# A change to a kernel

A Trainium2 kernel in Tile. Each change is traced through the code before it is run; then its result is given, and at the end why.

## The inputs

From the reference program:

~~~python
D_MODEL = 1024
BATCH = 1
SEQ = 1024
DEPTH = 1
DEC_BATCH = 8
DEC_SEQ = 8
PAST_LEN = 256
PAGE_SIZE = 128
GDN_HEADS = 4
GDN_DK = 128
GDN_DV = 128
GDN_QKV = GDN_HEADS * (2 * GDN_DK + GDN_DV)
CONV_W = 4
GDN_CHUNK = 64
NSA_HEADS = 8
NSA_KV_HEADS = 2
NSA_HD = 64
NSA_REP = NSA_HEADS // NSA_KV_HEADS
CMP_LEN = 32
CMP_STRIDE = 16
SEL_BLOCK = 64
N_SEL = 16
WINDOW = 512
Q_BLOCK = 128
SAMPLE_Q_BLOCK = 1
NSA_KV_W = 2 * NSA_KV_HEADS * NSA_HD
MIX_W = GDN_HEADS * GDN_DV + NSA_HEADS * NSA_HD
D_FF = (8 * D_MODEL + 3 * 256 - 1) // (3 * 256) * 256
IN_SIZES = (GDN_QKV, GDN_HEADS, GDN_HEADS, GDN_HEADS * GDN_DV,
            NSA_HEADS * NSA_HD, NSA_KV_W, NSA_KV_W, NSA_KV_W, 3 * NSA_HEADS)
IN_SPLITS = tuple(int(s) for s in np.cumsum(IN_SIZES)[:-1])
N_IN = sum(IN_SIZES)
NEG_INF = -1e30
FORCE_BONUS = 1e4
EPS = 1e-6
kernel_name = "hybrid_gdn_nsa_decode_step"
~~~

The reference program's inputs, by name, type and shape:

~~~text
x_prompt: float32 [1, 1024, 1024]
x_sample: float32 [8, 8, 1024]
cache_cmp_kv: float32 [1, 20, 128, 2, 2, 64]
cache_slc_kv: float32 [1, 20, 128, 2, 2, 64]
page_table: int32 [8, 2]
cache_win_kv: float32 [1, 8, 256, 2, 2, 64]
state_gdn: float32 [1, 8, 4, 128, 128]
state_conv: float32 [1, 8, 3, 1536]
norm_mix: float32 [1, 1024]
w_in: float32 [1, 1024, 3360]
conv_w: float32 [1, 4, 1536]
gdn_a_log: float32 [1, 4]
gdn_dt_bias: float32 [1, 4]
gdn_norm: float32 [1, 128]
nsa_cmp_w: float32 [1, 32, 2, 64, 64]
nsa_cmp_pe: float32 [1, 32, 2, 64]
nsa_norm: float32 [1, 64]
w_out: float32 [1, 1024, 1024]
norm_ffn: float32 [1, 1024]
w_ffn_in: float32 [1, 1024, 5632]
w_ffn_out: float32 [1, 2816, 1024]
norm_final: float32 [1024]
~~~

## The kernel

This version passes the check below. Parts that the changes do not touch are left out, as marked.

~~~python
from contextlib import ExitStack
import concourse.bass as bass
import concourse.tile as tile
from concourse import mybir
from concourse._compat import with_exitstack
from concourse.masks import make_identity
F32 = mybir.dt.float32
F32R = mybir.dt.float32r
I32 = mybir.dt.int32
BF16 = mybir.dt.bfloat16
AF = mybir.ActivationFunctionType
OP = mybir.AluOpType
PSUM = bass.MemoryType.PSUM
DRAM = bass.MemoryType.DRAM
D = 1024
T = 1024
NSEQ, TS = 8, 8
NS = NSEQ * TS
N_IN = 3360
D_FF = 2816
NFF = D_FF // 128
EPS = 1e-6
NEG = -1e30
C_QKV, C_BA, C_GATE, C_NQ, C_CMP, C_SLC, C_WIN, C_NG = 0, 1536, 1544, 2056, 2568, 2824, 3080, 3336
# ... lines 25 to 31 stand in the diff
class Piece:
    def __init__(self, name, t0, nt, samples):
        self.name, self.t0, self.nt, self.samples = name, t0, nt, samples
        self.np = nt * 128
        self.n = self.np + (NS if samples else 0)
        k = -(-self.n // 512)
        self.sub = self.n // k
        self.subs = [(i * self.sub, self.sub) for i in range(k)]
        self.tiles = [(t, i * 128, 128) for i, t in enumerate(range(t0, t0 + nt))]
        if samples:
            self.tiles.append((8, self.np, NS))
class Filler:
    def __init__(self, tc, main):
        self.gens, self.left = [], 0.0
        self.tc, self.main, self.on = tc, main, False
    def add(self, gen):
        self.gens.append(gen)
        return gen
    def run(self, us):
        self.left += us
        while self.left > 0 and self.gens:
            self._step()
        self.left = min(self.left, 0.0)
    def drain(self, gen=None):
        while self.gens and (gen is None or gen in self.gens):
            self._step()
    def _step(self):
        self.on = True
        try:
            self.left -= next(self.gens[0])
        except StopIteration:
            self.gens.pop(0)
        self.on = False
@with_exitstack
def hybrid_step(ctx, tc, I, O, NA=4, dbg=None, upto=99, F=()):
    nc = tc.nc
    A = Piece("a", 0, NA, False)
    B = Piece("b", NA, 8 - NA, True)
    def dram(name, shape):
        if dbg is not None and name in dbg:
# ... lines 72 to 74 left out
    consts = ctx.enter_context(tc.tile_pool(name="consts", bufs=1))
    wpool = ctx.enter_context(tc.tile_pool(name="wpool", bufs=1))
    small = ctx.enter_context(tc.tile_pool(name="small", bufs=1))
# ... lines 78 to 80 left out
    main = []
    def note(ins):
        if not fl.on:
            main.append(ins.ins)
    def mm(*a, **k):
        if fl.on and LOW:
# ... lines 87 to 92 left out
    fl = Filler(tc, main)
    FS = dict(F)
    def fill(us, kind="x"):
        fl.run(us * FS.get(kind, 1.0))
# ... lines 97 to 110 left out
    def rsqrt(out, ss, scale, eps, n, tag="rs"):
        t = small.tile([128, 16], F32, name="rs_t", tag=tag, bufs=1 if tag == "rsd" else 4)
        p = ss.shape[0]
        nc.vector.tensor_scalar(t[0:p, 0:n], ss, scale, eps, op0=OP.mult, op1=OP.add)
        nc.gpsimd.tensor_tensor(out, t[0:p, 0:n], mhalf[0:p, 0:n], op=OP.pow)
    def load_w(parts, nk, n, name):
# ... lines 117 to 120 left out
        nc.scalar.activation(hi, raw, AF.Copy)
# ... lines 122 to 124 left out
    def split(hi, lo, src):
        nc.scalar.activation(hi, src, AF.Copy)
# ... lines 127 to 144 left out
    def x_rows(t, c0=0, c1=D):
        if t < 8:
            return I["x_prompt"][0, t * 128:(t + 1) * 128, c0:c1]
        return I["x_sample"].rearrange("s t c -> (s t) c")[:, c0:c1]
    def sumsq(src, ss, m, width):
        scr = small.tile([128, width], F32, name="sq", tag=f"sq{width}", bufs=1)
        nc.scalar.activation(scr[0:m], src, AF.Square, accum_out=ss)
    def norm_T(xt, m, gb, hi, lo, c0, out, dump, ps=pd, st=None, ss=None):
        if ss is None:
            ss = small.tile([128, 1], F32, name="n_ss", tag="n_ss", bufs=2)
            nc.scalar.activation(dump[0:m], xt[0:m], AF.Square, accum_out=ss[0:m])
        r = small.tile([128, 1], F32, name="n_r", tag="n_r", bufs=2)
        rsqrt(r[0:m], ss[0:m], 1.0 / D, EPS, 1, "rsd")
        nc.vector.scalar_tensor_tensor(out[0:m], xt[0:m], r[0:m], gb[0:m], op0=OP.mult, op1=OP.mult)
        for q in range(2):
            if ps is pf:
                fill(1.2, "h")
            pt = ps(name="pt")
            for k in range(4):
                tp(pt[:, k * m:k * m + m], out[0:m, (4 * q + k) * 128:(4 * q + k + 1) * 128],
                                    ident[0:m, 0:m])
            v = pt[:, 0:4 * m].rearrange("p (k m) -> p k m", k=4)
            split(hi[:, 4 * q:4 * q + 4, c0:c0 + m], lo[:, 4 * q:4 * q + 4, c0:c0 + m], v)
        if st is not None and m == NS:
            beside(st, hi[:, :, c0:c0 + m], lo[:, :, c0:c0 + m])
# ... lines 170 to 173 left out
    def make_hT(P, pool, xpool, dpool, tag, bufs):
        hi = pool.tile([128, 8, P.n], F32R, name="hT", tag="hT", bufs=1)
        lo = pool.tile([128, 8, P.n], F32R, name="lT", tag="lT", bufs=1)
        st = pool.tile([128, 8, 2 * NS], F32R, name="sT", tag="sT", bufs=1) if P.samples else None
        for t, c0, m in P.tiles:
            xt = xpool.tile([128, D], F32, name="xt", tag=tag, bufs=bufs)
            nc.sync.dma_start(xt[0:m], x_rows(t))
            if not gb0:
                gb0.append(bcast_row(I["norm_mix"], "gb", small, "gb"))
            dump = dpool.tile([128, D], BF16, name="dump", tag="dump", bufs=1)
            norm_T(xt, m, gb0[0], hi, lo, c0, xt, dump, pf if P is B else pd, st)
        return hi, lo, st
    def right(name):
        return tc.alloc_tile_pool(name=name, bufs=1, side="right", reuse_waits="tile")
    hb, ha, hs = right("hb"), right("ha"), right("hs")
    gb0 = []
    x0 = tc.alloc_tile_pool(name="x0", bufs=1, reuse_waits="tile")
    hT = make_hT(A, ha, x0, x0, "x0", XB)
# ... lines 192 to 199 left out
    nc.gpsimd.affine_select(ramp, ramp, pattern=[[-1, 1024]], compare_op=OP.is_ge, fill=NEG,
# ... lines 201 to 203 left out
    nc.gpsimd.affine_select(wramp, wramp, pattern=[[1, 640]], compare_op=OP.is_gt, fill=NEG,
# ... lines 205 to 207 left out
    nc.vector.tensor_scalar(cramp, cramp, 15.5, None, op0=OP.add)
    nc.gpsimd.affine_select(cramp, cramp, pattern=[[-16, 120]], compare_op=OP.is_ge, fill=NEG,
# ... lines 210 to 221 left out
    nc.gpsimd.affine_select(neg, neg, pattern=[[-1, 128]], compare_op=OP.is_ge, fill=NEG,
# ... lines 223 to 225 left out
    nc.gpsimd.affine_select(negT, negT, pattern=[[1, 128]], compare_op=OP.is_ge, fill=NEG,
# ... lines 227 to 235 left out
    nc.gpsimd.affine_select(neg_s.rearrange("p (s t) -> p s t", t=TS),
                            neg[0:NS, 0:NS].rearrange("p (s t) -> p s t", t=TS),
                            pattern=[[TS, NSEQ], [0, TS]], compare_op=OP.is_ge, fill=NEG,
                            base=TS - 1, channel_multiplier=-1)
    neg_sT = consts.tile([NS, NS], F32, name="neg_sT")
    nc.gpsimd.affine_select(neg_sT.rearrange("p (s t) -> p s t", t=TS),
                            negT[0:NS, 0:NS].rearrange("p (s t) -> p s t", t=TS),
                            pattern=[[-TS, NSEQ], [0, TS]], compare_op=OP.is_ge, fill=NEG,
# ... lines 244 to 263 left out
    for i in range(2):
        cw_row = small.tile([4, 768], F32, name="cw_row", tag="xn", bufs=2)
# ... lines 266 to 289 left out
    kvm = tc.alloc_tile_pool(name="kvm", bufs=1)
# ... lines 291 to 299 left out
    gg, dcs, eds, egs, bes = (kvm.tile([128, 9, 4], F32, name=n) for n in ("gg", "dcs", "eds", "egs", "bes"))
# ... lines 301 to 309 left out
    def kv_rows(br, t, n=1):
# ... lines 311 to 315 left out
    def in_proj(P, hT, pool, pool1):
        hi, lo, st_ = hT
        w_in = I["w_in"][0]
        def feature(c0, evac):
            w = [load_w([(w_in[512 * k:512 * k + 512, c0:c0 + 128], 0)], 4, 128, "wi") for k in range(2)]
            for s0, ns in P.subs:
                acc = pd()
                for k in range(8):
                    wh, wl = w[k // 4]
                    mm3(acc[:, 0:ns], wh[:, k % 4], wl[:, k % 4], hi[:, k, s0:s0 + ns], lo[:, k, s0:s0 + ns],
                        k == 0, k == 7)
                    if k == 7:
                        evac(s0, ns, acc)
                    yield pe_us(3 * ns)
        def token(parts, n, evac):
            w = [load_w([(w_in[256 * k:256 * k + 256, c0:c0 + m], c) for c0, m, c in parts], 2, n, "wt")
                 for k in range(4)]
            for t, c0, m in P.tiles:
                acc = pd()
                for k in range(8):
# ... lines 336 to 338 left out
                    else:
                        rows(acc, n, hi[:, k, c0:c0 + m], lo[:, k, c0:c0 + m], wh[:, k % 2], wl[:, k % 2],
                             k == 0, k == 7)
                    if k == 7:
                        if m == NS:
                            s = pool.tile([NS, 288], F32, name="srow", tag="srow", bufs=1)
                            nc.scalar.activation(s[:, 0:n], acc[NS:2 * NS, 0:n], AF.Copy)
                            nc.vector.tensor_tensor(s[:, 0:n], acc[0:NS, 0:n], s[:, 0:n], op=OP.add)
                            acc = s
                        evac(t, c0, m, acc)
                    yield pe_us((2 if m == NS else 3) * n)
        def evac_small(t, c0, m, acc):
            kv_evac("w", t, m, acc)
            nc.scalar.activation(sm[0:m, t], acc[0:m, 256:288], AF.Copy)
        def kv_evac(br, t, m, acc):
            if t == 8:
                st = Vn[br]
                nc.scalar.activation(st, acc[0:m, 0:256], AF.Copy)
# ... lines 357 to 367 left out
            nc.scalar.activation(st, acc[:, 0:256], AF.Copy)
            nc.sync.dma_start(kv_rows(br, t).rearrange("t c g d -> t (c g d)"), st)
        def part1():
            yield from token([(C_WIN, 256, 0), (C_NG, 24, 256), (C_BA, 8, 280)], 288, evac_small)
            nx = 3 + P.np + (11 * NSEQ if P.samples else 0)
            ny = nx - 3
            for f in range(12):
# ... lines 375 to 379 left out
                def evac(s0, ns, acc, xp=xp, xs=xs):
                    npr = min(ns, P.np - s0)
                    nc.scalar.activation(xp[:, 3 + s0:3 + s0 + npr], acc[:, 0:npr], AF.Copy)
                    if npr < ns:
                        nc.scalar.activation(xs[:, :, 3:11], acc[:, npr:ns].rearrange("p (s t) -> p s t", t=TS),
                                             AF.Copy)
                yield from feature(C_QKV + 128 * f, evac)
# ... lines 387 to 392 left out
                nc.scalar.activation(y, xp[:, 0:ny], AF.Copy, scale=cw[:, f, 0:1])
                for j in range(1, 4):
                    nc.vector.scalar_tensor_tensor(y, xp[:, j:j + ny], cw[:, f, j:j + 1], y, op0=OP.mult, op1=OP.add)
                th = xp[:, 0:ny]
                nc.scalar.activation(th, y, AF.Tanh)
                nc.vector.scalar_tensor_tensor(y, th, 1.0, y, op0=OP.add, op1=OP.mult)
# ... lines 399 to 404 left out
            for q in range(2):
                def evac(t, c0, m, acc, q=q):
                    th = pool1.tile([128, 256], F32, name="gth", tag="gth", bufs=2)
                    nc.scalar.activation(th[0:m], acc[0:m, 0:256], AF.Tanh, scale=0.5)
                    nc.vector.tensor_scalar(th[0:m], th[0:m], 0.5, 0.5, op0=OP.mult, op1=OP.add)
                    nc.vector.tensor_tensor(th[0:m], acc[0:m, 0:256], th[0:m], op=OP.mult)
                    nc.sync.dma_start(gs_d[row0(t):row0(t) + m, 256 * q:256 * q + 256], th[0:m])
                yield from token([(C_GATE + 256 * q, 256, 0)], 256, evac)
        def part2():
            yield from token([(C_SLC, 256, 0)], 256, lambda t, c0, m, acc: kv_evac("s", t, m, acc))
            def cmp_evac(t, c0, m, acc):
                st = pool.tile([128, 256], F32, name="kvst", tag="kvst", bufs=2)
                nc.scalar.activation(st[0:m], acc[0:m, 0:256], AF.Copy)
# ... lines 418 to 420 left out
            yield from token([(C_CMP, 256, 0)], 256, cmp_evac)
            for f in range(4):
                qt = pool.tile([128, P.n], F32, name="qt", tag="y", bufs=2)
                def evac(s0, ns, acc, qt=qt, f=f):
                    nc.scalar.activation(qt[:, s0:s0 + ns], acc[:, 0:ns], AF.Copy, scale=qsc[:, f:f + 1])
                yield from feature(C_NQ + 128 * f, evac)
# ... lines 427 to 429 left out
    def cmp_T(st, dst, sub0):
        fill(0.4, "c")
        pt = pm(name="pct")
        for c in range(2):
            tp(pt[:, 128 * c:128 * c + 128], st[:, 128 * c:128 * c + 128], ident)
        for c in range(2):
            for g in range(2):
                v = pt[64 * g:64 * g + 64, 128 * c:128 * c + 128].rearrange("p (s l e) -> p s l e", s=8, l=8)
                for e in range(2):
                    o = dst[64 * e:64 * e + 64, c, :, g, sub0:sub0 + 8].rearrange("p l s -> p s l")
                    if (g + e) % 2 == 0:
                        nc.scalar.activation(o, v[:, :, :, e], AF.Copy)
                    else:
                        nc.vector.tensor_copy(o, v[:, :, :, e])
    def token_scalars(P):
# ... lines 445 to 451 left out
        nc.vector.tensor_scalar(e, e, 1.0, None, op0=OP.add)
# ... lines 453 to 455 left out
        nc.vector.tensor_scalar(b, b, 1.0, None, op0=OP.add)
        nc.vector.reciprocal(beta[:, t0:t1], b)
        z = tmp(4, "sz")
        nc.vector.tensor_tensor(z, sm[:, t0:t1, 28:32], bc(dtb[:, None, :], [128, n, 4]), op=OP.add)
# ... lines 460 to 464 left out
        nc.vector.tensor_tensor(z, z, u, op=OP.add)
        nc.vector.tensor_tensor(gg[:, t0:t1], z, bc(nega[:, None, :], [128, n, 4]), op=OP.mult)
        for a, b, m, U, same in ((t0, min(t1, 8), 128, umr, bc(ones, [128, 128])), (8, t1, NS, um_sr, same_s)):
            if a < b:
                w = 4 * (b - a)
                p = pm(name="pdc")
                g = gg[0:m, a:b].rearrange("p t h -> p (t h)")
# ... lines 472 to 501 left out
    def u4(pool, name, bufs=1, p=128, n=512, tag=None):
# ... lines 503 to 506 left out
    def gdn_G(gp, t, m):
        NG, NGT = (neg, negT) if m == 128 else (neg_s, neg_sT)
        sc = []
        for i in (1, 0, 2):
            x = gp.tile([128, 4, 128], F32, name="sc", tag="sc" if i else "B", bufs=2 if i else 1)
            nc.sync.dma_start(x[:, :, 0:m], sT_d[4 * i:4 * i + 4, :, row0(t):row0(t) + m].rearrange("f p t -> p f t"))
            sc.append(x)
# ... lines 514 to 522 left out
        pwT = u4(gp, "pwT", tag="A")
        nc.vector.tensor_tensor(h4(pwT, m, m), bc(NGT[0:m, None, 0:m], [m, 4, m]), h4(pw, m, m), op=OP.subtract)
        nc.scalar.activation(pwT[0:m, 0:4 * m], pwT[0:m, 0:4 * m], AF.Exp)
        nc.vector.tensor_tensor(h4(pw, m, m), h4(pw, m, m), bc(NG[0:m, None, 0:m], [m, 4, m]), op=OP.add)
        nc.scalar.activation(pw[0:m, 0:4 * m], pw[0:m, 0:4 * m], AF.Exp)
        kr, qT, vr = sc
        ss = small.tile([128, 8], F32, name="ss", tag="ss8", bufs=2)
        kn, vb = u4(gp, "kn", 2), u4(gp, "vb", 2)
        for i, (x, dst) in enumerate(((kr, kn), (qT, None), (vr, vb))):
# ... lines 532 to 535 left out
            if i < 2:
                for h in range(4):
                    sumsq(p[0:m, 128 * h:128 * h + 128], ss[0:m, 4 * i + h:4 * i + h + 1], m, 128)
            if dst is not None:
                nc.scalar.activation(dst[0:m], p[0:m], AF.Copy)
        r = small.tile([128, 8], F32, name="r8", tag="r8", bufs=2)
        rsqrt(r[0:m], ss[0:m], 1.0, EPS, 8)
        br = small.tile([128, 8], F32, name="br", tag="br", bufs=2)
# ... lines 544 to 560 left out
        be = small.tile([128, 4], F32, name="be", tag="be", bufs=4)
# ... lines 562 to 569 left out
    def gdn_blocks(gp, R):
# ... lines 571 to 592 left out
        for k, src in enumerate((x, xT)):
# ... lines 594 to 599 left out
    def gdn_inverse(gp, R, xz):
# ... lines 601 to 656 left out
        nc.scalar.activation(zv[0:64, :, 64:128], p4[0:64, 0:256].rearrange("p (h d) -> p h d", h=4),
                             AF.Copy, scale=-1.0)
        return Z
    def gdn_out(gp, t, m, po, rq):
        gs = u4(gp, "gs", tag="gs")
        nc.sync.dma_start(gs[0:m], gs_d[row0(t):row0(t) + m])
        ss = small.tile([128, 4], F32, name="oss", tag="oss", bufs=2)
        for h in range(4):
            sumsq(po[0:m, 128 * h:128 * h + 128], ss[0:m, h:h + 1], m, 128)
        nc.vector.tensor_tensor(ss[0:m], ss[0:m], rq[0:m, 4:8], op=OP.mult)
        r = small.tile([128, 4], F32, name="orr", tag="orr", bufs=2)
        rsqrt(r[0:m], ss[0:m], 1.0 / 128, EPS, 4)
        nc.vector.tensor_tensor(r[0:m], r[0:m], rq[0:m, 0:4], op=OP.mult)
        on = u4(gp, "on", tag="nw")
        nc.vector.tensor_tensor(on[0:m], po[0:m], gs[0:m], op=OP.mult)
        nc.vector.tensor_tensor(h4(on, m), h4(on, m), bc(r[0:m, :, None], [m, 4, 128]), op=OP.mult)
        nc.gpsimd.dma_start(mix_d[row0(t):row0(t) + m, 0:512], on[0:m])
    def gdn_chunk(gp, t, R, xz):
# ... lines 675 to 687 left out
        nc.scalar.activation(nw, pw, AF.Copy, scale=-1.0)
# ... lines 689 to 695 left out
        nc.scalar.activation(vn, pu, AF.Copy)
# ... lines 697 to 708 left out
        nc.vector.tensor_tensor(S1, h4(sg, 128), h4(pS, 128), op=OP.add)
        gdn_out(gp, t, 128, po, R["rq"])
    def gdn_sample(gp, R, xz):
# ... lines 712 to 727 left out
        wq = gp.tile([128, 4, NSEQ, 2, TS], F32, name="wq", tag="A", bufs=1)
        nc.scalar.activation(wq[:, :, :, 0], pw[:, 0:4 * m].rearrange("p (h s t) -> p h s t", h=4, t=TS), AF.Copy)
# ... lines 730 to 751 left out
        vn = u4(gp, "vn", tag="A")
        nc.scalar.activation(vn[0:m], pz[0][0:m], AF.Copy)
        nc.vector.tensor_tensor(vn[0:m], pu[0:m], vn[0:m], op=OP.subtract)
        oq = u4(gp, "oq", tag="nw")
        nc.scalar.activation(oq[0:m], pz[1][0:m], AF.Copy)
# ... lines 757 to 762 left out
        nc.vector.tensor_tensor(ot[0:m], po[0:m], oq[0:m], op=OP.add)
        gdn_out(gp, 8, m, ot, R["rq"])
        for s in range(NSEQ):
# ... lines 766 to 774 left out
            nc.vector.tensor_tensor(Ss, Ss, h4(p, 128), op=OP.add)
# ... lines 776 to 778 left out
    def gdn(name, tiles):
        nonlocal gz, Zf_s
        gp = tc.alloc_tile_pool(name="gp" + name, bufs=1, reuse_waits="tile")
# ... lines 782 to 791 left out
        before = None
        for t, c0, m in tiles:
# ... lines 794 to 815 left out
    def compress_prompt(pool, n0, n):
        cwt = load_cmpw(pool, "cmpw")
        s0 = n0 // 8 * 8
        cmpT = pool.tile([128, 2, 8, 2, n0 + n + 1 - s0], F32, name="cmpT", tag="cmpT", bufs=1)
        for t in range(s0 // 8, (n0 + n + 1) // 8):
            st = pool.tile([128, 256], F32, name="cst", tag="cst", bufs=2)
            nc.sync.dma_start(st, kv_rows("c", t).rearrange("t c g d -> t (c g d)"))
            cmp_T(st, cmpT, 8 * t - s0)
        def evac(c, p):
            if c == 0:
                nc.scalar.activation(Kc[0:64, :, n0:n0 + n], p, AF.Identity, bias=pec[:, 0:1])
                t = pool.tile([64, 2, n], F32, name="ckt", tag="ckt", bufs=1)
                nc.vector.tensor_scalar(t, p, pec[:, 0:1], None, op0=OP.add)
                nc.vector.tensor_tensor(Kc[64:128, :, n0:n0 + n], t, Kc[0:64, :, n0:n0 + n], op=OP.subtract)
            else:
                nc.vector.tensor_scalar(cvT[:, :, n0:n0 + n], p, pec[:, 1:2], None, op0=OP.add)
        compress(cwt, cmpT, n0 - s0, n, evac)
# ... lines 833 to 839 left out
    def page_index():
        pt = consts.tile([128, 16], I32, name="pt")
        nc.sync.dma_start(pt, bass.AP(tensor=I["page_table"].tensor, offset=0, ap=[[0, 128], [1, 16]]))
        ptf = consts.tile([128, 16], F32, name="ptf")
        nc.vector.tensor_copy(ptf, pt)
# ... lines 845 to 847 left out
        nc.vector.scalar_tensor_tensor(idx, ptf, 128.0, row, op0=OP.mult, op1=OP.add)
# ... lines 849 to 853 left out
    def compress_sample(pool):
# ... lines 855 to 859 left out
        for c in range(2):
# ... lines 861 to 863 left out
            for e in range(2):
                for hh in range(2):
                    for g in range(2):
                        nc.vector.tensor_copy(sT[64 * e:64 * e + 64, c, :, g, 128 + hh], v[64 * e:64 * e + 64, hh, :, e])
# ... lines 868 to 872 left out
        def evac(c, p):
            nc.vector.tensor_copy(pec[:, c:c + 1], p[:, 0, 128:129])
            nc.vector.tensor_scalar(ct[c], p, pec[:, c:c + 1], None, op0=OP.add)
# ... lines 876 to 883 left out
    def pieces(nt, front):
        k = -(-(front + 128 * nt) // 512)
        out, c = [], 0
        for i in range(k):
            w = 128 * (nt // k + (1 if i >= k - nt % k else 0)) + (front if i == 0 else 0)
            out.append((c, w))
            c += w
        return out
# ... lines 892 to 914 left out
    def attention(tiles, name):
        ap_ = tc.alloc_tile_pool(name="ap" + name, bufs=1, reuse_waits="tile")
        t_end = tiles[-1][0] + 1
        for g in range(2):
# ... lines 919 to 928 left out
            for t, c0, m in tiles:
                attend(ap_, g, t, KV)
        ap_.release()
    def attend(ap_, g, t, KV):
        osb = ap_.tile([128, 256], F32, name="osb", tag="osb", bufs=1)
        qf = ap_.tile([128, 4, 128], F32, name="qf", tag="qf", bufs=1)
        src = q_d[4 * g:4 * g + 4, :, row0(t):row0(t) + 128].rearrange("h d t -> d h t")
# ... lines 936 to 942 stand in the diff
        branches = [("s", 0, t + 1, ramp, 896 - 128 * t), ("w", w0 * 128, t + 1 - w0, wramp, 512 - 128 * (t - w0))]
        for hp in range(2):
            pt = {}
            for j in range(2):
                r = 2 * hp + j
                h = 4 * g + r
                slope = 2.0 ** -(h + 1)
                mx = small.tile([128, 8], F32, name="mx", tag="mx", bufs=3)
                sums = small.tile([128, 3], F32, name="sums", tag="sums", bufs=3)
                nkc = min(63, 8 * t + 7)
                for bi, (br, k0, nt, base, b0) in enumerate(branches):
                    K = KV[br][0]
# ... lines 955 to 961 stand in the diff
                        mm(p[:, 0:w], ql[:, r], K[0:64, k0 + o:k0 + o + w], start=False, stop=True)
                        f = 0
                        if front and i == 0:
                            f = front
# ... lines 966 to 985 stand in the diff
                nc.vector.reciprocal(co, sums)
                nc.vector.tensor_tensor(co, co, gates[:, t, 3 * h:3 * h + 3], op=OP.mult)
# ... lines 988 to 994 stand in the diff
            jobs = [("c", 0, nkc, Vc[0:nkc, g])]
            for br, k0, nt, base, b0 in branches:
                for i in range(nt):
                    jobs.append((br, i, 128, KV[br][1][:, k0 // 128 + i].rearrange("p e d -> p (e d)")))
            acc = pacc()
            groups, i = [], 0
            while i < len(jobs):
# ... lines 1002 to 1004 left out
            def values(gi, ph, pl):
                for a, (br, kt, nk, V) in enumerate(groups[gi]):
                    last = gi == len(groups) - 1 and a == len(groups[gi]) - 1
                    c = slice(256 * a, 256 * a + 256)
                    mm(acc[:, 0:256], V, ph[0:nk, c], start=gi == a == 0, stop=False)
                    mm(acc[:, 0:256], V, pl[0:nk, c], start=False, stop=last)
            ready = []
            for gi, two in enumerate(groups):
                kk = two[0][2]
                fill(0.3, "V")
# ... lines 1015 to 1021 stand in the diff
                ph = ap_.tile([128, 512], F32R, name="ph", tag="ph", bufs=2)
                pl = ap_.tile([128, 512], F32R, name="pl", tag="pl", bufs=2)
                split(ph[0:kk, 0:w], pl[0:kk, 0:w], p[0:kk, 0:w])
                ready.append((gi, ph, pl))
                if len(ready) == 2:
                    values(*ready.pop(0))
            for x in ready:
# ... lines 1029 to 1031 left out
            nc.scalar.activation(oT, acc[:, 0:256], AF.Copy)
# ... lines 1033 to 1035 left out
                tp(po[:, 128 * j:128 * j + 128], oT[:, 128 * j:128 * j + 128], ident)
            v = po[:, 0:256].rearrange("p (j e d) -> p j e d", j=2, e=2)
            nc.scalar.activation(osb[:, 128 * hp:128 * hp + 128].rearrange("p (j d) -> p j d", j=2), v[:, :, 0], AF.Copy)
            nc.vector.tensor_tensor(osb[:, 128 * hp:128 * hp + 128].rearrange("p (j d) -> p j d", j=2),
                                    osb[:, 128 * hp:128 * hp + 128].rearrange("p (j d) -> p j d", j=2), v[:, :, 1],
                                    op=OP.add)
        nsa_out(ap_, t, 128, osb, 4 * g, 4)
# ... lines 1043 to 1049 stand in the diff
        r = small.tile([128, 8], F32, name="r8n", tag="r8n", bufs=2)
        rsqrt(r[0:m, 0:nh], ss[0:m, 0:nh], 1.0 / 64, EPS, nh)
        nc.vector.tensor_tensor(sq[0:m].rearrange("p (h d) -> p h d", h=nh), osb[0:m].rearrange("p (h d) -> p h d", h=nh),
                                bc(r[0:m, 0:nh, None], [m, nh, 64]), op=OP.mult)
        o = 512 + 64 * h0
        nc.gpsimd.dma_start(mix_d[row0(t):row0(t) + m, o:o + n], sq[0:m])
    def sample_attention(sp):
# ... lines 1057 to 1075 left out
        slope = consts.tile([128, 1], F32, name="slope")
# ... lines 1077 to 1085 left out
        nc.vector.tensor_copy(slope, psl[:, 0:1])
        nc.vector.tensor_scalar(nslope, slope, -1.0, None, op0=OP.mult)
# ... lines 1088 to 1097 left out
        nc.vector.tensor_scalar(wbase, base, -256.5, NEG, op0=OP.is_lt, op1=OP.mult)
        nc.vector.tensor_tensor(wbase, wbase, base, op=OP.add)
# ... lines 1100 to 1103 left out
        nc.vector.tensor_scalar(late, kn_t, 0.5, NEG, op0=OP.is_gt, op1=OP.mult)
        nc.vector.tensor_tensor(kn_t, kn_t, late, op=OP.add)
# ... lines 1106 to 1109 left out
        nc.vector.tensor_scalar(cb, cb, tcol, 15.5, op0=OP.subtract, op1=OP.add)
        nc.vector.memset(cb[:, :, 15:16], NEG)
        for a in range(4):
            for dst, src, w in ((nbase, kn_t, TS), (cbase, cb, 16)):
                nc.gpsimd.affine_select(dst[:, a], src, pattern=[[-64, NSEQ], [0, w]], compare_op=OP.is_ge, fill=NEG,
                                        base=128 * a, channel_multiplier=1)
                nc.gpsimd.affine_select(dst[:, a], dst[:, a], pattern=[[64, NSEQ], [0, w]], compare_op=OP.is_ge,
                                        fill=NEG, base=63 - 128 * a, channel_multiplier=-1)
        oacc = pacc(name="oacc")
        for a in range(4):
# ... lines 1120 to 1131 left out
            mx = small.tile([128, 6], F32, name="smx", tag="smx", bufs=1)
            sums = small.tile([128, 3], F32, name="ssum", tag="ssum", bufs=1)
            nm = small.tile([128, 3], F32, name="snm", tag="snm", bufs=1)
            sc = {}
            for bi, br in ((1, "s"), (2, "w")):
# ... lines 1137 to 1143 left out
                nc.scalar.activation(kT, pk, AF.Copy)
# ... lines 1145 to 1152 left out
                nc.vector.tensor_tensor_reduce(out=st[:, 0:256], in0=p[:, 0:256], in1=base if br == "s" else wbase,
                                               scale=1.0, scalar=NEG,
                                               op0=OP.add, op1=OP.max, accum_out=mx[:, 2 * bi:2 * bi + 1])
                nc.vector.tensor_tensor_reduce(out=st[:, 256:320], in0=p[:, 256:320],
                                               in1=nbase[:, a].rearrange("p s t -> p (s t)"), scale=1.0,
                                               scalar=mx[:, 2 * bi:2 * bi + 1], op0=OP.add, op1=OP.max,
                                               accum_out=mx[:, 2 * bi + 1:2 * bi + 2])
                sc[br] = (st, mx[:, 2 * bi + 1:2 * bi + 2], bi)
# ... lines 1161 to 1165 left out
            nc.vector.tensor_tensor_reduce(out=st, in0=p[:, 0:128], in1=cbase[:, a].rearrange("p s n -> p (s n)"),
                                           scale=1.0, scalar=NEG, op0=OP.add, op1=OP.max, accum_out=mx[:, 0:1])
            sc["c"] = (st, mx[:, 0:1], 0)
            for br in "csw":
                st, cur, bi = sc[br]
                nc.vector.tensor_tensor(nm[:, bi:bi + 1], cur, nslope, op=OP.mult)
                nc.scalar.activation(st, st, AF.Exp, scale=slope, bias=nm[:, bi:bi + 1], accum_out=sums[:, bi:bi + 1])
# ... lines 1173 to 1176 left out
            for br in "csw":
                st, cur, bi = sc[br]
                nc.vector.tensor_scalar(st, st, co[:, bi:bi + 1], None, op0=OP.mult)
                fill(0.8, "s")
                pp = pm(name="spp")
                if br == "c":
                    tp(pp[:, 0:128], st, ident)
                    t_ = sp.tile([128, 128], F32, name="spTc", tag="spTc", bufs=1)
                    nc.scalar.activation(t_, pp[:, 0:128], AF.Copy)
                else:
# ... lines 1187 to 1190 left out
                    nc.scalar.activation(t_[:, 0:256], pp[:, 0:256], AF.Copy)
# ... lines 1192 to 1194 left out
            for s in range(2):
# ... lines 1196 to 1201 left out
                for i, (l, r) in enumerate(mms):
                    mm(o, l, r, start=i == 0, stop=i == len(mms) - 1)
        oT = sp.tile([128, 8, NS], F32, name="soT", tag="soT", bufs=1)
        nc.scalar.activation(oT.rearrange("p h (s t) -> p h s t", t=TS),
                             oacc.rearrange("p (s h t) -> p h s t", s=NSEQ, h=8), AF.Copy)
        osb = sp.tile([128, 512], F32, name="sosb", tag="sosb", bufs=1)
        for g in range(2):
# ... lines 1209 to 1212 left out
            nc.scalar.activation(osb[0:NS, 256 * g:256 * g + 256], po[0:NS, 0:256], AF.Copy)
        nsa_out(sp, 8, NS, osb, 0, 8)
    def dense(P, side):
        n = P.n
        psd = pd
        def pool_(nm, sd=side):
            return tc.alloc_tile_pool(name=nm + P.name, bufs=1, side=sd, reuse_waits="tile")
        lp_ = small if P is A else pool_("ld")
        xp_ = pool_("x1")
        mp_ = pool_("mh")
        gp_ = pool_("gg", "right")
        mh = mp_.tile([128, 8, n], F32R, name="mh", tag="mh", bufs=1)
        ml = mp_.tile([128, 8, n], F32R, name="ml", tag="ml", bufs=1)
        ms = mp_.tile([128, 8, 2 * NS], F32R, name="ms", tag="ms", bufs=1) if P.samples else None
        for t, c0, m in P.tiles:
            for q in range(2):
                mt = (gp_ if P is A else lp_).tile([128, 512], F32, name="mt", tag="gh" if q else "gl", bufs=5 if P is A else 2)
                nc.sync.dma_start(mt[0:m], mix_d[row0(t):row0(t) + m, 512 * q:512 * q + 512])
                gcol = gdn_gcol if q == 0 else nsa_gcol
                pt = (psd if P is A else pf)(name="pt")
                for k in range(4):
                    tp(pt[:, k * m:k * m + m], mt[0:m, 128 * k:128 * k + 128],
                                        ident[0:m, 0:m])
                v = pt[:, 0:4 * m].rearrange("p (k m) -> p k m", k=4)
                h_ = mh[:, 4 * q:4 * q + 4, c0:c0 + m]
                l_ = ml[:, 4 * q:4 * q + 4, c0:c0 + m]
                nc.scalar.activation(h_, v, AF.Copy, scale=gcol)
                nc.vector.scalar_tensor_tensor(l_, v, gcol, h_.bitcast(F32), op0=OP.mult, op1=OP.subtract)
                if m == NS and q == 1:
                    beside(ms, mh[:, :, c0:c0 + m], ml[:, :, c0:c0 + m])
                yield pe_us(8 * m)
        x1 = {}
        def add_rows(t, m, cs, acc):
            nc.vector.tensor_tensor(x1[t][0:m, cs], acc[0:m, 0:256], x1[t][0:m, cs], op=OP.add)
            if m == NS:
                nc.vector.tensor_tensor(x1[t][0:m, cs], acc[m:2 * m, 0:256], x1[t][0:m, cs], op=OP.add)
        ss4 = small.tile([128, 5, 4], F32, name="f_ss4", tag="f_ss4", bufs=1)
        def squares(t, m, i, q, cs, dump):
            nc.scalar.activation(dump, x1[t][0:m, cs], AF.Square, accum_out=ss4[0:m, i, q:q + 1])
        def total(m, i):
            s1 = small.tile([128, 1], F32, name="f_s", tag="n_ss", bufs=2)
            nc.vector.tensor_reduce(s1[0:m], ss4[0:m, i], axis=mybir.AxisListType.X, op=OP.add)
            return s1
        for t, c0, m in P.tiles:
            x1[t] = xp_.tile([128, D], F32, name=f"x1{t}", tag=f"x1{t}", bufs=1)
            nc.sync.dma_start(x1[t][0:m], x_rows(t))
        for q in range(4):
            cs = slice(256 * q, 256 * q + 256)
            w = [load_w([(I["w_out"][0, 256 * k:256 * k + 256, cs], 0)], 2, 256, "wo") for k in range(4)]
            for t, c0, m in P.tiles:
                acc = psd("acc_o")
                for k in range(8):
                    wh, wl = w[k // 2]
                    if m == NS:
                        rows_s(acc, 256, ms[:, k], wh[:, k % 2], wl[:, k % 2], k == 0, k == 7)
                    else:
                        rows(acc, 256, mh[:, k, c0:c0 + m], ml[:, k, c0:c0 + m], wh[:, k % 2], wl[:, k % 2],
# ... lines 1270 to 1277 stand in the diff
        hl = mp_.tile([128, 8, n], F32R, name="hl", tag="ml", bufs=1)
        hs_ = mp_.tile([128, 8, 2 * NS], F32R, name="hs_", tag="ms", bufs=1) if P.samples else None
        def norms(c0_, c1_):
# ... lines 1281 to 1287 stand in the diff
            squares(t, m, i, q, cs, y[:, cs])
            if q < 3:
                return
            r = small.tile([128, 1], F32, name="f_r", tag="n_r", bufs=2)
            s1 = total(m, i)
            rsqrt(r[0:m], s1[0:m], 1.0 / D, EPS, 1, "rsd")
            nc.vector.scalar_tensor_tensor(y, x1[t][0:m], r[0:m], gf[0:m], op0=OP.mult, op1=OP.mult)
            dst = O["y_p"][0, t * 128:(t + 1) * 128] if t < 8 else O["y_s"].rearrange("s t c -> (s t) c")
            nc.sync.dma_start(dst, y)
        w1 = I["w_ffn_in"][0]
        w2 = I["w_ffn_out"][0]
        ys = None
        for f0, nf in FF_CHUNKS:
            gts = []
            final = f0 + nf == NFF
            for f in range(f0, f0 + nf):
                gh = gp_.tile([128, n], F32R, name="gh", tag="gh", bufs=5)
                gl = gp_.tile([128, n], F32R, name="gl", tag="gl", bufs=5)
                gs = gp_.tile([128, 2 * NS], F32R, name="gs", tag="gs", bufs=5) if P.samples else None
                wg = [load_w([(w1[512 * k:512 * k + 512, 128 * f:128 * f + 128], 0)], 4, 128, "wg") for k in range(2)]
                wu = [load_w([(w1[512 * k:512 * k + 512, D_FF + 128 * f:D_FF + 128 * f + 128], 0)], 4, 128, "wu")
                      for k in range(2)]
                for s0, ns in P.subs:
                    if f == 0:
                        yield from norms(-(-s0 // 128) * 128 if s0 else 0, s0 + ns)
                    ac = []
                    for w in (wg, wu):
                        acc = psd("acc_f")
                        for k in range(8):
                            wh, wl = w[k // 4]
                            mm3(acc[:, 0:ns], wh[:, k % 4], wl[:, k % 4], hh[:, k, s0:s0 + ns], hl[:, k, s0:s0 + ns],
                                k == 0, k == 7)
                            if k < 7:
                                yield pe_us(3 * ns)
                        ac.append(acc)
                        if w is wg:
                            yield pe_us(3 * ns)
                    th = gp_.tile([128, P.sub], F32, name="th", tag="th", bufs=2)
                    nc.scalar.activation(th, ac[0][:, 0:ns], AF.Tanh, scale=0.5)
                    nc.vector.scalar_tensor_tensor(th, th, 1.0, ac[0][:, 0:ns], op0=OP.add, op1=OP.mult)
                    nc.vector.scalar_tensor_tensor(th, th, 0.5, ac[1][:, 0:ns], op0=OP.mult, op1=OP.mult)
                    split(gh[:, s0:s0 + ns], gl[:, s0:s0 + ns], th)
                    if P.samples and s0 + ns == n:
                        beside(gs, gh[:, P.np:n], gl[:, P.np:n])
                    yield pe_us(3 * ns)
                gts.append((gh, gl, gs))
            if final:
                gf = bcast_row(I["norm_final"], "gf", small, "gb")
                ys = [mp_.tile([128, k, D], F32, name="ys", tag=g, bufs=1) for k, g in ((2, "mh"), (3, "ml"))]
            def load(q):
                w = []
                for i in range(0, nf, 2):
                    k = min(2, nf - i)
                    r0 = 128 * (f0 + i)
# ... lines 1342 to 1344 left out
            for q, tile_ in ([(q, x) for x in P.tiles for q in range(4)] if final else
                             [(q, x) for q in range(4) for x in P.tiles]):
                t, c0, m = tile_
                cs = slice(256 * q, 256 * q + 256)
                if final:
                    w = ws[q]
                elif c0 == 0:
                    w = load(q)
                acc = psd("acc_d")
                for i in range(nf):
                    wh, wl = w[i // 2]
                    gh, gl, gs = gts[i]
                    if m == NS:
                        rows_s(acc, 256, gs, wh[:, i % 2], wl[:, i % 2], i == 0, i == nf - 1)
                    else:
                        rows(acc, 256, gh[:, c0:c0 + m], gl[:, c0:c0 + m], wh[:, i % 2], wl[:, i % 2],
                             i == 0, i == nf - 1)
                    if i == nf - 1:
                        add_rows(t, m, cs, acc)
                        if final:
                            finish(t, m, c0 // 128, q, cs)
                    yield pe_us(512 if m == NS else 768)
        gp_.release()
        mp_.release()
        xp_.release()
        if P is B:
            lp_.release()
    def conv_states():
        pst = pd(name="pst")
        for i in range(2):
            srows = small.tile([24, 768], F32, name="srows", tag="xn", bufs=2)
# ... lines 1376 to 1380 left out
    def conv_out(pool):
        for i in range(3):
# ... lines 1383 to 1386 left out
            nc.scalar.activation(cno, p[0:27], AF.Copy)
# ... lines 1388 to 1396 left out
    a1, a2 = in_proj(A, hT, ha, hs)
    for _ in a1:
        pass
    fl.add(a2)
    hT = make_hT(B, hb, small, hs, "xn", 2)
    hs.release()
    with_pool("cpa", compress_sample)
    token_scalars(A)
    def project_b():
        ha.release()
        conv_states()
        ib = right("ib")
        b1, b2 = in_proj(B, hT, ib, ib)
        yield from b1
        def rest():
            conv_out(ib)
            for i, us in enumerate(b2):
                yield us
                if i == HOLD:
                    break
            def rest2():
                yield from b2
# ... lines 1419 to 1421 left out
        fl.add(rest())
    later = []
    pb = fl.add(project_b())
    gdn("a", A.tiles)
    fl.drain(a2)
    with_pool("cpp", compress_prompt, 0, 8 * NA - 1)
    attention(A.tiles, "a")
    fl.drain()
    fl.add(later[0])
    token_scalars(B)
    nc.gpsimd.dma_start(sm_d, gates[0:NS, 8])
    da = dense(A, "right")
    fl.add(da)
    gdn("b", B.tiles)
    nc.gpsimd.dma_start(O["gdn_p"][0, 0].rearrange("h k v -> k h v"), S[0])
    for s in range(NSEQ):
        nc.gpsimd.dma_start(O["win_s"][0, s, 0:248], I["cache_win"][0, s, 8:256])
    while len(fl.gens) > 1:
        fl._step()
    with_pool("cpb", compress_prompt, 8 * NA - 1, 64 - 8 * NA)
    attention(B.tiles[:-1], "b")
    with_pool("sp", sample_attention)
    fl.drain()
    kvm.release()
    for _ in dense(B, "left"):
        pass
_INS = [("x_prompt", "x_prompt"), ("x_sample", "x_sample"), ("cache_cmp", "cache_cmp_kv"), ("cache_slc", "cache_slc_kv"),
        ("page_table", "page_table"), ("cache_win", "cache_win_kv"), ("state_gdn", "state_gdn"),
        ("state_conv", "state_conv"), ("norm_mix", "norm_mix"), ("w_in", "w_in"), ("conv_w", "conv_w"),
        ("gdn_a_log", "gdn_a_log"), ("gdn_dt_bias", "gdn_dt_bias"), ("gdn_norm", "gdn_norm"), ("cmp_w", "nsa_cmp_w"),
        ("cmp_pe", "nsa_cmp_pe"), ("nsa_norm", "nsa_norm"), ("w_out", "w_out"), ("norm_ffn", "norm_ffn"),
        ("w_ffn_in", "w_ffn_in"), ("w_ffn_out", "w_ffn_out"), ("norm_final", "norm_final")]
_OUTS = [("y_p", (1, 1024, 1024)), ("y_s", (8, 8, 1024)), ("cmp_p", (1, 1, 1024, 2, 2, 64)),
# ... lines 1455 to 1457 left out
def kernel(**inputs):
    import numpy as _np
    import concourse.bacc as _bacc
    from concourse.bass_utils import run_bass_kernel_spmd as _run
    nc = _bacc.Bacc("TRN2", target_bir_lowering=False, num_devices=1)
    arrays, I, O = {}, {}, {}
# ... lines 1464 to 1466 left out
        I[short] = nc.dram_tensor(f"in_{short}", a.shape, mybir.dt.from_np(a.dtype), kind="ExternalInput").ap()
# ... lines 1468 to 1472 left out
    return tuple(r.results[0][f"out_{short}"] for short, _ in _OUTS)
~~~

## The check

Each version is built for the chip and then run in the instruction-level simulator with its race detector on. The run must end, and the outputs must be finite and agree with the reference within bounds. A version can fail by a data race, a semaphore race, a deadlock, NaN or inf, wrong values, a read of memory that it has not written, or a refusal by the build. The simulator fills memory that was never written with NaN and refuses most reads of bytes that still belong to an earlier tile. Tile gives a tile its slot at its first write; tiles of one tag take their slots in the order in which the code first writes them, while other ready work may be reordered; a deadlock over slots is found when the kernel is built.

## Change 1, to the kernel above

~~~diff
--- before.py
+++ after.py
@@ -25,7 +25,7 @@
 WR = 2
 XB = 4
 LOW = 200
-HOLD = 110
+HOLD = 140
 FF_CHUNKS = ((0, 4), (4, 4), (8, 4), (12, 4), (16, 4), (20, 2))
 def bc(ap, shape):
     return ap.to_broadcast(shape)
@@ -936,7 +936,7 @@
         nc.sync.dma_start(qf[0:64], src)
         nc.sync.dma_start(qf[64:128], src)
         qh = ap_.tile([128, 4, 128], F32R, name="qh", tag="qh", bufs=2)
-        nc.vector.tensor_copy(qh, qf)
+        nc.scalar.activation(qh, qf, AF.Copy)
         ql = ap_.tile([64, 4, 128], F32R, name="ql", tag="ql", bufs=1)
         nc.vector.tensor_tensor(ql, qf[0:64], qh[0:64], op=OP.subtract)
         w0 = max(0, t - 4)
@@ -955,7 +955,8 @@
                     front = CF if br == "s" else 0
                     s = ap_.tile([128, 128 * nt], F32, name="s" + br, tag="s" + br, bufs=3)
                     prev = NEG
-                    for i, (o, w) in enumerate(pieces(nt, front)):
+                    ps = pieces(nt, front)
+                    for i, (o, w) in enumerate(ps):
                         fill(0.3, "S")
                         p = pm(name="psc")
                         mm(p[:, 0:w], qh[:, r], K[:, k0 + o:k0 + o + w], start=True, stop=False)
@@ -966,20 +967,21 @@
                             sc = ap_.tile([128, 64], F32, name="sc_", tag="sc_", bufs=3)
                             nc.vector.tensor_tensor_reduce(out=sc[:, 0:nkc], in0=p[:, 0:nkc],
                                                            in1=cramp[:, 56 - 8 * t:56 - 8 * t + nkc], scale=1.0,
-                                                           scalar=NEG, op0=OP.add, op1=OP.max, accum_out=mx[:, 6:7])
-                            pt["c", j] = (sc, mx[:, 6:7])
-                        cur = mx[:, 3 * bi + i:3 * bi + i + 1]
+                                                           scalar=NEG, op0=OP.add, op1=OP.max, accum_out=mx[:, 0:1])
+                            pt["c", j] = sc
+                        k = 1 + bi if i == len(ps) - 1 else 3 + i
+                        cur = mx[:, k:k + 1]
                         d = o + f - front
                         nc.vector.tensor_tensor_reduce(out=s[:, d:d + w - f], in0=p[:, f:w],
                                                        in1=base[:, b0 + d:b0 + d + w - f], scale=1.0,
                                                        scalar=prev, op0=OP.add, op1=OP.max, accum_out=cur)
                         prev = cur
-                    pt[br, j] = (s, cur)
+                    pt[br, j] = s
                 nm = small.tile([128, 3], F32, name="nm", tag="nm", bufs=3)
                 co = small.tile([128, 3], F32, name="co", tag="co", bufs=3)
+                nc.vector.tensor_scalar(nm, mx[:, 0:3], -slope, None, op0=OP.mult)
                 for bi, br in enumerate("csw"):
-                    s, cur = pt[br, j]
-                    nc.vector.tensor_scalar(nm[:, bi:bi + 1], cur, -slope, None, op0=OP.mult)
+                    s = pt[br, j]
                     e = s[:, 0:nkc] if br == "c" else s
                     nc.scalar.activation(e, e, AF.Exp, scale=slope, bias=nm[:, bi:bi + 1],
                                          accum_out=sums[:, bi:bi + 1])
@@ -988,7 +990,7 @@
                 if t == 0:
                     nc.vector.tensor_tensor(co[:, 0:1], co[:, 0:1], c_valid, op=OP.mult)
                 for bi, br in enumerate("csw"):
-                    s, _ = pt[br, j]
+                    s = pt[br, j]
                     e = s[:, 0:nkc] if br == "c" else s
                     (nc.gpsimd if br == "w" else nc.vector).tensor_scalar(e, e, co[:, bi:bi + 1], None, op0=OP.mult)
             fill(4.0, "P")
@@ -1015,7 +1017,7 @@
                 p = pf(name="ppt")
                 for a, (br, kt, nk, V) in enumerate(two):
                     for j in range(2):
-                        s = pt[br, j][0]
+                        s = pt[br, j]
                         c = 256 * a + 128 * j
                         tp(p[0:nk, c:c + 128], s[:, 128 * kt:128 * kt + nk], ident)
                 w = 256 * len(two)
@@ -1043,7 +1045,7 @@
     def nsa_out(pool, t, m, osb, h0, nh):
         n = 64 * nh
         sq = pool.tile([128, n], F32, name="osq", tag="osq", bufs=1)
-        nc.vector.tensor_tensor(sq[0:m], osb[0:m], osb[0:m], op=OP.mult)
+        nc.scalar.activation(sq[0:m], osb[0:m], AF.Square)
         ss = small.tile([128, 8], F32, name="ss8", tag="ss8n", bufs=2)
         nc.vector.tensor_reduce(ss[0:m, 0:nh], sq[0:m].rearrange("p (h d) -> p h d", h=nh), axis=mybir.AxisListType.X,
                                 op=OP.add)
@@ -1270,8 +1272,9 @@
                              k == 0, k == 7)
                     if k == 7:
                         add_rows(t, m, cs, acc)
-                        th = gp_.tile([128, P.sub], F32, name="th", tag="th", bufs=2)
-                        squares(t, m, c0 // 128, q, cs, th[0:m, 0:256])
+                        if P is B:
+                            th = gp_.tile([128, P.sub], F32, name="th", tag="th", bufs=2)
+                            squares(t, m, c0 // 128, q, cs, th[0:m, 0:256])
                     yield pe_us(512 if m == NS else 768)
         gb = bcast_row(I["norm_ffn"], "gb", lp_, "gb")
         hh = mp_.tile([128, 8, n], F32R, name="hh", tag="mh", bufs=1)
@@ -1281,7 +1284,7 @@
             for t, c0, m in P.tiles:
                 if c0_ <= c0 < c1_:
                     xn = small.tile([128, D], F32, name="xn", tag="xn", bufs=2)
-                    norm_T(x1[t], m, gb, hh, hl, c0, xn, xn, st=hs_, ss=total(m, c0 // 128))
+                    norm_T(x1[t], m, gb, hh, hl, c0, xn, xn, st=hs_, ss=total(m, c0 // 128) if P is B else None)
                     yield pe_us(16 * m)
         def finish(t, m, i, q, cs):
             y = ys[i // 2][0:m, i % 2] if i < 4 else ys[1][0:m, 2]
~~~

### Trace

1. Hunks, in diff order.
 - `HOLD` 110 → 140: the trip at which `rest()` leaves `b2`.
 - `qh` (F32R, tag "qh", bufs 2) is written by ScalarE instead of VectorE.
 - `pieces(...)` is held in a local `ps`.
 - `mx` columns: compressed maximum 6 → 0, the last piece of a branch → `1 + bi`, other pieces → `3 + i`. `pt` entries become bare tiles.
 - Three one-column writes of `nm` become one op on `mx[:, 0:3]`.
 - Two unpackings and one `[0]` follow the new `pt`.
 - `nsa_out`: `sq` comes from a ScalarE Square.
 - `dense`: the out-projection squares, with `th`, run for B only.
 - `norms`: A passes `ss=None`, so `norm_T` squares the row itself, with `xn` as dump.

2. Does trip 140 exist in `b2`? B has NA = 4, so its tiles are 4..7 plus the sample tile: five. Token C_SLC yields 5*8 = 40 times (0..39), C_CMP another 40 (40..79). B.n = 512 + 64 = 576, k = 2, sub = 288, so each feature yields 2*8 = 16. Four features give 80..143, 144 in all. Trip 110 is feature 1, second sub, k = 6. Trip 140 is feature 3, second sub, 140 - 136 = 4, so k = 4. The break is still reached and three trips remain for `rest2`.

3. Does the break close `b2` or leave an accumulator in danger? The closure of `rest2` still holds `b2`, so `yield from b2` resumes at k = 5. The `acc` from `pd` stays open between, with k = 0..4 issued. The old stop at k = 6 also left one open, so the new position needs its own check: the main code reached meanwhile is attention over A, taking `pm`, `pf` and `pacc`, then `token_scalars(B)`, taking `pm`. `rest2` goes into the filler before `da`, so `dense(A)` asks for no `pd` tile until `rest2` ends. The open group is not displaced on the printed lines.

4. Is anything needed earlier than `rest2` now supplies it? The last query evacuation is in trip 143, issued by `rest2`. `while len(fl.gens) > 1: fl._step()` finishes `rest2` before `attention(B.tiles[:-1], "b")` loads from `q_d`. `fl.drain()` before `later[0]` runs `project_b` and `rest` to their ends. The lines that append to `later` are left out and unchanged.

5. `nc.scalar.activation(qh, qf, AF.Copy)`: is every byte read later written? `qf[0:64]` and `qf[64:128]` are both loaded, and the copy covers [128, 4, 128]. F32 to F32R by ScalarE is what `split` does for its `hi`. The VectorE subtraction for `ql` reads the rounded `qh[0:64]`, so the residue is that of the value actually used. The cross-engine dependency is through tracked tiles. Closed.

6. `mx` columns, first trip t = 0. Branch s: nt = 1, with `front` columns ahead; one piece if 128 + CF is at most 512. The compressed scores give column 0; i = 0 is the last piece, k = 1 + 0 = 1. Branch w: nt = 1, one piece, k = 1 + 1 = 2. Columns 0, 1, 2 are all written. CF's value is not printed; its width has to reach nkc = 63 as `p[:, 0:nkc]` lies within the front.

7. Last trip t = 7, taking a 64-column front. s: 64 + 1024 = 1088, three pieces; columns 3, 4, then 1. Each reads `prev`: NEG, column 3, column 4. w: w0 = 3, nt = 5, 640 columns, two pieces; columns 3, then 2. Middle trip t = 4: s has 64 + 640 = 704, two pieces, columns 3 then 1; w has nt = 5, columns 3 then 2. The largest index is 4 in a tile of width 8, and `cur` never equals `prev`.

8. Does w's reuse of column 3 spoil the s chain? The s piece that reads column 3 as `scalar=prev` is issued before w's first piece, both on VectorE. The column is the same region of the same tracked tile, so the overwrite is a recorded dependency. The Trainium skill warns that VectorE's drain does not make a same-engine read-after-write safe for a [P,1] scalar; here w piece 1 reads column 3 just written by w piece 0. Tile tracks RAW, WAR and WAW through tile accesses and emits those waits, and no critical section disables that. The old chain had the same kind of read at another column; the new overlap is covered by the access history.

9. Does `nm` pair each maximum with its branch? `"csw"` gives c → 0, s → 1, w → 2, and `mx[:, 0:3]` holds c, s, w in that order. The single `tensor_scalar` comes after both branches have finished for that j, so all three columns are written. Mixed columns could give an overflow; they are not mixed.

10. Uses of `pt`: the writes are `pt["c", j] = sc` and `pt[br, j] = s`. Reads are the exp loop, the coefficient loop and `s = pt[br, j]` in the transposes. All take a bare tile. Locals `ps` and `k` replace no name read later on the printed lines; `K` and `k0` are distinct. Lines 1002 to 1004 build `groups` and are unchanged.

11. `nsa_out`: `activation(sq[0:m], osb[0:m], AF.Square)` reads SBUF and writes SBUF, m = 128 or 64. `osb` has had both `hp` halves written, or both `g` halves in the sample. Square has a 1 ULP budget in the Trainium skill's ScalarE tables page. The reduce then reads exactly `sq[0:m]`. Values keep.

12. `dense(A)` with `ss=None`: `norm_T` takes `n_ss`, then `activation(dump[0:m], xt[0:m], AF.Square, accum_out=ss[0:m])`. `xt` is `x1[t]` and `dump` is `xn`, different tiles, so the input survives. Is `xn` as both dump and `out` a hazard? The VectorE write of `out` follows the ScalarE write of the same tile, a tracked WAW, and it reads `x1[t]`, not the dump. `x1[t]` has all four q blocks added by then, since `norms` starts after the w_out loop. The sum runs over 1024 columns, matching 1/D.

13. Does A leave `ss4` unwritten for a reader? `finish` calls `squares` at q = 0, 1, 2, 3 for each tile before `total`, because the final order puts q inside the tile. So `ss4[0:m, i]` has four fresh columns. A's `ss4` first write moves later, and B's comes only after `fl.drain()`, so the single slot has no crossed order.

14. Slot order for `xn` and `n_ss` (two slots each): the new first write is the Square, waiting for the tile two turns back, whose readers are earlier transposes and an earlier rsqrt. No waiter precedes its releaser. Fewer `th` tiles in A leave two slots for the FFN's own. B keeps th at 288 columns, at least 256, and still fills `ss4` at q = 0..3 before `total`.

15. Weighing: no fault was met. The riskiest new access is the shared scratch column 3 of `mx`, closed by distinct final columns 1 and 2 with VectorE order plus tracked dependencies. The next is `HOLD` 140 against 144 trips, closed by the count and by `rest2` ahead of `da`. Unseen lines around `later` and the filler's `mm` leave a small remainder. The forecast is that the check is passed.

Verdict before the run: it passes the check (chance of passing: 92 in 100).

### Result

The version passed the check.

## Why change 1 passed

A near version deadlocked:

~~~text
DeadlockException: Deadlock detected!
Tile gf_21954 (needed by I-21955, InstDMACopy from kernel.py::173) is waiting for a slot of tag 'gb' of pool 'small' (bufs=1); all of that tag's slots are held by gf_17016.
Tile f_ss4_7960 (needed by I-17052, InstActivation from kernel.py::1252) is waiting for a slot of tag 'f_ss4' (without tag= or offset=, a tile's tag is its name) of pool 'small' (bufs=1); all of that tag's slots are held by f_ss4_16172.
Tile wuh_17430 (needed by I-17431, InstActivation from kernel.py::122) is waiting for a slot of tag 'wh' of pool 'wpool' (bufs=6); all of that tag's slots are held by wgh_17231, wgh_17237, wgh_17418, wgh_17424, wuh_17243, wuh_17249.
[cut]
~~~

From that version to this one (the hunks that bear on the fault; 11 others are left out):

~~~diff
--- before.py
+++ after.py
@@ -45,5 +44,5 @@
     def __init__(self, tc, main):
         self.gens, self.left = [], 0.0
-        self.tc, self.main, self.on, self.mark = tc, main, False, False
+        self.tc, self.main, self.on = tc, main, False
     def add(self, gen):
         self.gens.append(gen)
@@ -1273,6 +1274,6 @@
                         add_rows(t, m, cs, acc)
                         if P is B:
-                            sq = lp_.tile([128, 256], F32, name="sq", tag="mt0", bufs=4)
-                            squares(t, m, c0 // 128, q, cs, sq[0:m])
+                            th = gp_.tile([128, P.sub], F32, name="th", tag="th", bufs=2)
+                            squares(t, m, c0 // 128, q, cs, th[0:m, 0:256])
                     yield pe_us(512 if m == NS else 768)
         gb = bcast_row(I["norm_ffn"], "gb", lp_, "gb")
@@ -1283,6 +1284,4 @@
             for t, c0, m in P.tiles:
                 if c0_ <= c0 < c1_:
-                    if P is B:
-                        fl.run(FB)
                     xn = small.tile([128, D], F32, name="xn", tag="xn", bufs=2)
                     norm_T(x1[t], m, gb, hh, hl, c0, xn, xn, st=hs_, ss=total(m, c0 // 128) if P is B else None)
@@ -1303,13 +1302,6 @@
         ys = None
         for f0, nf in FF_CHUNKS:
-            if P is A and f0 + nf == NFF:
-                fl.mark = True
             gts = []
             final = f0 + nf == NFF
-            if f0 == 0:
-                yield from norms(0, P.subs[0][1])
-                if P is B:
-                    fl.drain()
-                    gp_ = pool_("gg", "right")
             for f in range(f0, f0 + nf):
                 gh = gp_.tile([128, n], F32R, name="gh", tag="gh", bufs=5)
@@ -1453,6 +1445,5 @@
     attention(B.tiles[:-1], "b")
     with_pool("sp", sample_attention)
-    while fl.gens and not fl.mark:
-        fl._step()
+    fl.drain()
     kvm.release()
     for _ in dense(B, "left"):
~~~

The fragile place is the single slot of `f_ss4`, with `gf` beside it in tag "gb". Both live in pool `small` with one buffer. Because `if P is B:` now guards `squares` in the out-projection, A first writes `ss4` in `finish`, inside its last FFN chunk. B first writes its own during its out-projection. `fl.drain()` before `for _ in dense(B, "left")` finishes A first, so B takes both slots after A has released them.

The near version had the same late write for A, but stopped the drain at `fl.mark`, which A sets on entering its last chunk. B's out-projection then wrote `f_ss4_16172` first. A's remaining work ran inside B through `fl.run(FB)` and the inner `fl.drain()`. A had loaded `gf_17016`, and its activation I-17052 needed `f_ss4_7960`. B keeps its `f_ss4` until its own `finish`, whose `gf_21954` waits for A's slot. B's later `n_ss` tiles, in code order behind those of A's remaining work, close the cycle; the `gf` wait is likely a consequence. The `wh` line is likely a consequence.

The rule that Tile gives a slot at first write, in code order within a tag, comes from the stated check. The holders come from the message.

On a chip. No chip run of this version is shown, and a pass in the simulator leaves that open.

The trace in hindsight. The forecast was right. Step 13 decided it: A's `ss4` write moves later, B's follows `fl.drain()`.

Step 8 is false in "at another column": for w the old index was 3*1+0 = 3, the same column. Only the s chain's reads of `prev` moved, from columns 0 and 1 to columns 3 and 4.

Step 11 is false in "ScalarE tables page": the 1 ULP budget for square stands on the Activation LUTs page.

Step 15 names "the shared scratch column 3" as riskiest; the near run shows the slot order of `f_ss4` was.

Steps 3, 6 and 10 lean on left-out lines. Step 3 also omits `gdn("b", B.tiles)`, where `rest2` can run. The pass settles these for the simulator only.

To carry over. When a change delays a tile's first write in one of two generators that share a tag with one buffer, check that the other generator cannot write that tag before the first has finished, and trace what each holds meanwhile.
